# A change to a kernel

A Trainium2 kernel in Tile. Each change is traced through the code before it is run; then its result is given, and at the end why.

## The inputs

From the reference program:

~~~python
D_MODEL = 1024
BATCH = 1
SEQ = 256
DEPTH = 2
GRID_W = 64
HEAD_DIM = 64
A_Q_HEADS = 8
A_KV_HEADS = 2
A_GROUP = A_Q_HEADS // A_KV_HEADS
B_HEADS = 4
B_V_DIM = 2 * HEAD_DIM
A_WIDTH = A_Q_HEADS * HEAD_DIM
B_WIDTH = B_HEADS * B_V_DIM
A_Q_COLS = A_Q_HEADS * HEAD_DIM
A_KV_COLS = A_KV_HEADS * HEAD_DIM
B_QK_COLS = 2 * B_HEADS * HEAD_DIM
B_V_COLS = B_HEADS * B_V_DIM
IN_COLS = A_Q_COLS + 2 * A_KV_COLS + 2 * B_QK_COLS + B_V_COLS
N_BRANCH = 2
D_FF = 2816
Q_BLOCK = 128
ROPE_THETA = 10000.0
ROPE_AXIS_DIM = HEAD_DIM // 2
N_ADA = 9
EPS = 1e-6
CTX_LEN = 256
MIX_HALF = D_MODEL // 2
RET_HEADS = 4
RET_DV = MIX_HALF // RET_HEADS
RET_DK = RET_DV // 2
RET_DECAY_BASE = 5
GLA_HEADS = 4
GLA_DV = MIX_HALF // GLA_HEADS
GLA_DK = GLA_DV // 2
GLA_GATE_RANK = 16
GLA_GATE_TAU = 16.0
SCAN_CHUNK = 64
RET_QK = RET_HEADS * RET_DK
RET_V = RET_HEADS * RET_DV
GLA_QK = GLA_HEADS * GLA_DK
GLA_V = GLA_HEADS * GLA_DV
ATT_HEAD_DIM = 64
ATT_Q_HEADS = D_MODEL // ATT_HEAD_DIM
def setup_inputs(seed=0):
    out = dict(first_inputs(seed))
    for name, value in second_inputs(seed + 1).items():
        if name != "x":
            out[name + "_2"] = value
    return out
def setup_inputs(seed=0):
    import zlib
    import numpy as np
    out = dict(_drawn_inputs(seed))
    spreads = {}
    factors = {'ada_b': 4.479,
     'norm_g': 7.278,
     'qk_g': 8.0,
     'lam_p': 8.0,
     'subln_g': 8.0,
     'b_gate': 24.742,
     'final_g': 2.777,
     'ev_gla_gk_b_2': 8.0,
     'ev_gla_norm_g_2': 91.068,
     'od_sink_2': 34.157,
     'ev_ret_theta_2': 6.468}
    for name, (base, spread) in spreads.items():
        noise = np.random.default_rng([zlib.crc32(name.encode()), seed]).standard_normal(out[name].shape)
        drawn = base * np.exp(spread * noise) if base else spread * noise
        out[name] = __import__('jax').numpy.asarray(drawn.astype(out[name].dtype))
    for name, factor in factors.items():
        out[name] = (out[name] * factor).astype(out[name].dtype)
    return out
~~~

## The kernel

This version passes the check below. Parts that the changes do not touch are left out, as marked.

~~~python
import math
from contextlib import ExitStack, contextmanager
import numpy as np
import concourse.bass as bass
import concourse.tile as tile
from concourse import mybir
from concourse._compat import with_exitstack
F32 = mybir.dt.float32
F32R = mybir.dt.float32r
BF16 = mybir.dt.bfloat16
I32 = mybir.dt.int32
AF = mybir.ActivationFunctionType
# ... lines 13 to 15 left out
DRAM = bass.MemoryType.DRAM
P = 128
T = 256
D = 1024
KT = D // P
FF = 2816
# ... lines 22 to 28 stand in the diff
    inv = (f(1.0) / (f(10000.0) ** (np.arange(0, 32, 2, dtype=f) / f(32)))).astype(f)
    def rope(row, col):
        c = np.zeros((T, 64), f)
        s = np.zeros((T, 64), f)
        for sec, pos in enumerate((row, col)):
# ... lines 34 to 39 left out
    def tiles(a):
# ... lines 41 to 45 left out
    s_, t_ = t[:, None], t[None, :]
# ... lines 47 to 77 left out
class Stream:
    def __init__(self, name, nraw, nw, ps_t, ps_n):
        self.name = name
        self.nraw = nraw
        self.nw = nw
        self.ps_t = ps_t
# ... lines 84 to 115 stand in the diff
    load(ident, A["k_f"][:, 0:128])
    identb = tl([P, P], BF16, "identb")
    nc.vector.tensor_copy(identb, ident)
    def const(c0, n, tag):
        t = pl([P, n], F32, tag)
        load(t, A["k_f"][:, c0 : c0 + n])
# ... lines 122 to 131 left out
    nc.gpsimd.memset(ones, 1.0)
    mhalf = tl([P, 16], F32, "mhalf")
    nc.gpsimd.memset(mhalf, -0.5)
    cc = tl([P, 24], F32, "cc")
    load(cc, A["cvec"])
# ... lines 137 to 194 stand in the diff
    def bg(n):
        for _ in range(min(n, len(queue))):
            queue.pop(0)()
    def need(*keys):
        while any(k not in scratch for k in keys):
            queue.pop(0)()
# ... lines 201 to 217 stand in the diff
        nc.scalar.copy(h, src)
        nc.vector.tensor_sub(l, src, h)
        return h, l
    def wload(S, ap, a, b):
        r = tl([P, D], F32, "rawx", X.nraw)
# ... lines 223 to 226 left out
        hv = h[:, : a * b].rearrange("p (a b) -> p a b", a=a)
        lv = l[:, : a * b].rearrange("p (a b) -> p a b", a=a)
# ... lines 229 to 234 left out
        mm(o, lhsT=lh, rhs=rh, start=first, stop=False)
        mm(o, lhsT=lh, rhs=rl, start=False, stop=False)
        mm(o, lhsT=ll, rhs=rh, start=False, stop=last)
    def proj_T(S, nT, W, c0, ps, nk=KT, n=256):
        tr_product(ps, nT, [wcols(S, W, k0, 4, c0, n) for k0 in range(0, nk, 4)], nk, n)
    def tr_product(ps, nT, ws, nk=KT, n=256):
        for b in range(n // P):
            o = ps[:, b * T : b * T + T]
            c = slice(b * P, b * P + P)
            for k in range(nk):
                wh, wl = ws[k // 4]
                nh, nl = nT(k)
                mm3(o, wh[:, k % 4, c], wl[:, k % 4, c], nh, nl, k == 0, k == nk - 1)
    def nat_product(o, nT, ws, t):
        tt = slice(t * P, t * P + P)
        for k in range(KT):
            wh, wl = ws[k // 4]
            nh, nl = nT(k)
            mm3(o, nh[:, tt], nl[:, tt], wh[:, k % 4, :], wl[:, k % 4, :], k == 0, k == KT - 1)
    def proj_N(S, nT, W, c0, outs):
        ws = [wcols(S, W, k0, 4, c0, 256) for k0 in (0, 4)]
        for t in range(2):
            nat_product(outs[t], nT, ws, t)
# ... lines 258 to 274 stand in the diff
        nc.scalar.activation(junk, x, AF.Square, accum_out=ss)
# ... lines 276 to 282 stand in the diff
                c = slice(kg * 512, kg * 512 + 512)
                n = b2()
                if rms:
                    nc.vector.scalar_tensor_tensor(n, xs[t][:, c], r, G[:, c], ALU.mult, ALU.mult)
                else:
# ... lines 288 to 294 stand in the diff
                c = slice(j * 512, j * 512 + 512)
                x = xs[t][:, c]
                tmp = b2()
                nc.vector.tensor_mul(tmp, accs[t][j], gate[:, c])
                if alpha is None:
# ... lines 300 to 303 left out
    def hidden_split(src, scale=None):
        hh, hl = b2(dt=F32R), b2(dt=F32R)
        if scale is None:
            nc.scalar.copy(hh, src)
            nc.vector.tensor_sub(hl, src, hh)
        else:
# ... lines 310 to 317 stand in the diff
            return tiles[k // 2][0][:, c], tiles[k // 2][1][:, c]
        return f
    def down(S, accs, hT, Wd, k0, nk, first, last):
        for k in range(nk):
            wh, wl = wload(S, Wd[(k0 + k) * P : (k0 + k + 1) * P, :].unsqueeze(1), 1, D)
            for t in range(2):
                tt = slice(t * P, t * P + P)
                for j in range(2):
                    c = slice(j * 512, j * 512 + 512)
                    hh, hl = hT(k)
                    mm3(accs[t][j], hh[:, tt], hl[:, tt], wh[:, 0, c], wl[:, 0, c], first and k == 0, last and k == nk - 1)
    def ffn(S, nT, wg, wu, wd, nbg):
        accs = [[bank("acc") for _ in range(2)] for _ in range(2)]
        NP = FF // 256
        for p in range(NP):
            pg = bank("gu")
            proj_T(S, nT, wg, p * 256, pg)
            pu = bank("gu")
            proj_T(S, nT, wu, p * 256, pu)
# ... lines 337 to 349 stand in the diff
        return ap.unsqueeze(2).broadcast_to([P, n, m])
    def bh(ap, n):
        return ap.unsqueeze(1).broadcast_to([P, n, ap.shape[-1]])
    def rope(src, nh, cos, sin, dst3, view):
# ... lines 354 to 359 left out
        for a, b in ((0, 16), (16, 0)):
            sv = sin3[:, :, a : a + 16].unsqueeze(1).broadcast_to([P, nh, 2, 16])
            nc.vector.tensor_mul(d4[:, :, :, a : a + 16], s4[:, :, :, b : b + 16], sv)
        nc.vector.tensor_add(dst3, view(t1), view(t2))
    def mixing(S, l, nT):
# ... lines 365 to 468 left out
        for i, sc in ((0, 0.125), (1, None)):
# ... lines 470 to 483 left out
        for t in range(2):
# ... lines 485 to 515 left out
            for b in range(2):
                pv = pt[:, b * 256 : b * 256 + 256].rearrange("p (b t) -> p b t", b=2)
                hv, lv = [a.rearrange("p (b t) -> p b t", b=2)[:, :, tt] for a in od[b]]
# ... lines 519 to 561 left out
    def layer_norm(S, xs, g, b):
        for t in range(2):
            x = xs[t]
            st = tl([P, 2, 6], F32, "bnst" + S.name, 2)
# ... lines 566 to 573 left out
    def mlp(S, nT, w1, w2):
        accs = [[bank("acc") for _ in range(2)] for _ in range(2)]
        NP = FF2 // 256
        for p in range(NP):
            ps = bank("gu")
            proj_T(S, nT, w1, p * 256, ps)
            hd = b2()
            nc.scalar.activation(hd, ps, AF.Relu)
            nc.scalar.activation(hd, hd, AF.Square)
            down(S, accs, kpairs([hidden_split(hd)]), w2, 2 * p, 2, p == 0, p == NP - 1)
            bg(2)
        return accs
    keep = {}
# ... lines 587 to 593 stand in the diff
        nc.vector.tensor_mul(yy, yy, xx)
        nc.vector.tensor_mul(y2, yy, yy)
        nc.vector.memset(acc, 1.0 / 19)
        for i in range(8, -1, -1):
            nc.vector.tensor_mul(acc, acc, y2)
            nc.vector.tensor_scalar_add(acc, acc, 1.0 / (2 * i + 1))
# ... lines 600 to 606 stand in the diff
        W = A["ev_w_in_2"][0]
        own = n == "c"
        def pr_T(c0):
            ps = bank(S.ps_t)
            proj_T(S, nT, W, c0, ps)
# ... lines 612 to 620 left out
        lgam = keep["lgam"]
# ... lines 622 to 628 left out
        def states(kd, v, tag):
            ps = bank("mi")
            for dr in range(2):
                for p in range(2):
# ... lines 633 to 638 left out
                    c = slice((2 * dr + p) * P, (2 * dr + p) * P + P)
                    for e in range(2):
                        h = 2 * p + e
                        for t in range(2):
                            mm(
# ... lines 644 to 656 stand in the diff
            for b in range(2):
                pg = pr_T(c0 + b * 256)
                g = b2()
                nc.scalar.activation(g, pg, AF.Tanh, scale=0.5)
                nc.vector.scalar_tensor_tensor(g, g, 1.0, pg, ALU.add, ALU.mult)
# ... lines 662 to 668 left out
        with phase_pool("ret" + n):
# ... lines 670 to 685 left out
            if own:
                for dr, ramp in enumerate((ramp_dn, ramp_up)):
                    o = b2()
                    nc.vector.scalar_tensor_tensor(
                        o.rearrange("p (a t) -> p a t", a=2), ka.rearrange("p (a t) -> p a t", a=2), 0.125,
                        powers(ramp, dr, False), ALU.mult, ALU.mult,
                    )
                    kd.append(o)
# ... lines 694 to 700 stand in the diff
                nc.vector.tensor_scalar_mul(d, pn[0], lgam[:, h : h + 1])
                nc.vector.scalar_tensor_tensor(d, pn[1], lgam[:, 4 + h : 5 + h], d, ALU.mult, ALU.add)
                nc.scalar.activation(d, d, AF.Exp)
                r = slice(64 * (h % 2), 64 * (h % 2) + 64)
# ... lines 705 to 714 left out
            for t in range(2):
                pso = bank(S.ps_n)
                for h in range(4):
# ... lines 718 to 724 left out
                    if not own:
                        for dr in range(2):
                            q = (h // 2) * T + t * P
                            mm(o, lhsT=qd[dr][:, q : q + P], rhs=S0[:, dr, h, :], start=False, stop=dr == 1)
# ... lines 729 to 738 stand in the diff
            nc.gpsimd.memset(gkw, 0.0)
            for dr in range(2):
                load(gkw[96 + 16 * dr : 112 + 16 * dr, dr * 256 : dr * 256 + 256], A["ev_gla_gk_w_2"][0, dr])
            gkb = rows_bcast(A["ev_gla_gk_b_2"][0].rearrange("a d -> (a d)"), 512, "gkb")
            ng = pl([P, 1], F32, "glang")
# ... lines 744 to 747 left out
            for k in range(KT):
                nh, nl = nT(k)
# ... lines 750 to 764 left out
            qb = b2()
            nc.scalar.mul(qb, pq, 0.125)
            pk = pr_T(1792)
            kb = b2()
            nc.scalar.copy(kb, pk)
# ... lines 770 to 776 stand in the diff
                tabs = []
                for dr in range(2):
                    E = pl([P, 2, 4, P], F32, "E4", 1)
                    Ei = pl([P, 2, P], F32, "Ei", 1)
# ... lines 781 to 787 stand in the diff
                        nc.scalar.activation(E[:, t, :, :], ps.rearrange("p (m t) -> p m t", m=4), AF.Exp, scale=1.0 / 16)
                        nc.scalar.activation(Ei[:, t, :], ps[:, 0:P], AF.Exp, scale=-1.0 / 16)
                    qdec, kinv, qx, kx = [pl([P, 2, P], F32, nm, 2) for nm in ("qdec", "kinv", "qx", "kx")]
                    kend = pl([P, 2, 64], F32, "kend", 2)
                    cs = slice(64 * dr, 64 * dr + 64)
# ... lines 793 to 798 left out
                    tot = [E[:, t, 2, 127:128] if dr == 0 else E[:, t, 2, 0:1] for t in range(2)]
                    q0 = None
                    if not own:
                        q0 = pl([P, P], F32, "q0", 2)
# ... lines 803 to 808 left out
                for e in range(2):
# ... lines 810 to 812 left out
                    for dr in range(2):
                        qdec, kinv, kend, qx, kx, q0 = tabs[dr]
# ... lines 815 to 823 left out
                    for dr in range(2):
                        qdec, kinv, kend, qx, kx, q0 = tabs[dr]
# ... lines 826 to 828 left out
                    for t in range(2):
# ... lines 830 to 836 left out
                        if not own:
                            for dr in range(2):
                                qdec, kinv, kend, qx, kx, q0 = tabs[dr]
# ... lines 840 to 845 left out
    def window():
# ... lines 847 to 855 left out
        ps = bank("mi")
# ... lines 857 to 861 left out
        ps = bank("mi")
# ... lines 863 to 867 left out
        ps = bank("gu")
# ... lines 869 to 880 left out
        for half in range(2):
# ... lines 882 to 885 left out
            for t in range(2):
# ... lines 887 to 896 left out
                for b in range(2):
                    pv = pt[:, b * 256 : b * 256 + 256].rearrange("p (b t) -> p b t", b=2)
# ... lines 899 to 902 left out
            for e in range(2):
# ... lines 904 to 906 left out
                for gp in range(2):
                    PT = []
                    for g in (2 * gp, 2 * gp + 1):
                        hq = kv * 4 + g
                        pT = pl([P, 4, T], F32, "PT4", 3)
                        for t in range(2):
# ... lines 913 to 932 left out
                            copy = nc.scalar.copy if t == 0 else nc.vector.tensor_copy
# ... lines 934 to 943 left out
        accs = [[bank("acc") for _ in range(2)] for _ in range(2)]
        down(X, accs, kpairs(oT), A["od_w_out_2"][0], 0, KT, True, True)
        return accs
    names = ["sh1", "sc1", "g1", "sh2", "sc2", "g2", "sh3", "sc3", "g3"]
    kinds = {"sh": "sh", "sc": "sc"}
# ... lines 949 to 955 stand in the diff
    for i in range(0, len(seq), 2):
        enqueue_pair(seq[i : i + 2])
    names2 = ["sh1", "sc1", "g1", "sh2", "sc2", "g2"]
    w0, w1 = A["w_mod_2"][0], A["w_mod_2"][1]
    for v, nme in enumerate(names2):
        kind = kinds.get(nme[:2], "gate")
        enqueue_pair([("C" + nme + "_0", w0, A["b_mod_2"][0], v, "c_ctx", kind, None), ("X" + nme + "_0", w0, A["b_mod_2"][0], v, "c_2", kind, None)])
    for v in range(2):
        kind = kinds.get(names2[v][:2], "gate")
        enqueue_pair([("C" + names2[v] + "_1", w1, A["b_mod_2"][1], v, "c_ctx", kind, None), ("X" + names2[v] + "_1", w1, A["b_mod_2"][1], v, "c_2", kind, None)])
    rest = [("X" + names2[v] + "_1", w1, A["b_mod_2"][1], v, "c_2", kinds.get(names2[v][:2], "gate"), None) for v in range(2, 6)]
    enqueue_pair(rest[0:2])
    enqueue_pair(rest[2:4])
    xs = []
    for t in range(2):
# ... lines 971 to 991 stand in the diff
        if l:
            need(f"sh1_{l}", f"sc1_{l}")
            G, SH = mod_get(f"sc1_{l}"), mod_get(f"sh1_{l}")
        nT = modulated(X, xs, G, SH, True)
        accs = ffn(X, nT, A["ffn_wg"][l, 0], A["ffn_wu"][l, 0], A["ffn_wd"][l, 0], 6)
# ... lines 997 to 1000 left out
        nT = modulated(X, xs, mod_get(f"sc2_{l}"), mod_get(f"sh2_{l}"), True)
# ... lines 1002 to 1007 left out
        nT = modulated(X, xs, mod_get(f"sc3_{l}"), mod_get(f"sh3_{l}"), True)
# ... lines 1009 to 1023 left out
    res = {"c": xc, "x": xs}
    for n in ("c", "x"):
        S = streams[n]
        u = n.upper()
        need(u + "sh1_0", u + "sc1_0")
        nT = modulated(S, res[n], mod_get(u + "sc1_0"), mod_get(u + "sh1_0"), False)
# ... lines 1030 to 1037 left out
        nT = modulated(S, res[n], mod_get(u + "sc2_0"), mod_get(u + "sh2_0"), False)
# ... lines 1039 to 1048 left out
    dump("sx1", xs)
    need("Xsh2_1", "Xsc2_1", "Xg2_1")
    nT = modulated(X, xs, mod_get("Xsc2_1"), mod_get("Xsh2_1"), False)
    accs = mlp(X, nT, A["mlp_w1_2"][1], A["mlp_w2_2"][1])
    residual(X, xs, accs, mod_get("Xg2_1"), ALPHA)
# ... lines 1054 to 1059 stand in the diff
        return np.ascontiguousarray(v.reshape(-1, P).T)
    cvec = np.concatenate([columns(a.pop(n)) for n in ("c", "c_2", "c_ctx_2")], axis=1)
    a["cvec"] = np.ascontiguousarray(cvec)
    b = a.pop("b_gate")
    a["bgate_c"] = np.ascontiguousarray(np.stack([columns(b[l]) for l in range(2)]))
# ... lines 1065 to 1070 left out
def kernel(**inputs):
# ... lines 1072 to 1074 left out
    arrays, args = {}, {}
    for name, a in host_arrays(inputs).items():
        arrays[f"in_{name}"] = a
        args[name] = nc.dram_tensor(f"in_{name}", a.shape, mybir.dt.from_np(a.dtype), kind="ExternalInput").ap()
# ... lines 1079 to 1083 left out
~~~

## The check

Each version is built for the chip and then run in the instruction-level simulator with its race detector on. The run must end, and the outputs must be finite and agree with the reference within bounds. A version can fail by a data race, a semaphore race, a deadlock, NaN or inf, wrong values, a read of memory that it has not written, or a refusal by the build. The simulator fills memory that was never written with NaN and refuses most reads of bytes that still belong to an earlier tile. Tile gives a tile its slot at its first write; tiles of one tag take their slots in the order in which the code first writes them, while other ready work may be reordered; a deadlock over slots is found when the kernel is built. The race detector takes semaphore waits and drains, with what follows from them, as order. Queue order serves between TensorE's matmuls and transposes, except in the row-tile case below; on another engine it does not order a compute instruction's write after an earlier compute instruction's read, whatever the distance. It also counts as data races, when nothing orders them, two engines on one PSUM bank and 32-partition quadrant, reads included; two matmuls from different row tiles of one tiling mode into one bank and quadrant; and two Pool instructions in which different Q7 cores both read or both write the same 16 partitions, the cores being counted from each operand's start partition. A wait on an engine's compute instruction covers its earlier compute instructions. Most reads of SBUF or PSUM bytes last written under another tensor's name are refused, padding included.

## Change 1, to the kernel above

~~~diff
--- before.py
+++ after.py
@@ -22,7 +22,371 @@
 FF2 = 4096
 ALPHA = 4.0 ** 0.25
 NEG = -1.0e30
-B2_BUFS = 28
+B2_BUFS = 14
+B2R_BUFS = 26
+F4_BUFS = 7
+SIZES = {16: 24, 128: 6, 256: 8, 512: 0, 1024: 0}
+VERBOSE = False
+class Op:
+    __slots__ = ("eng", "fns", "dur", "nbytes", "deps", "succ", "allocs", "tiles", "prio", "idx", "table", "acc")
+class Plan:
+    ENGINES = ("PE", "ACT", "DVE", "POOL", "SP")
+    SETS = {AF.Silu: 1, AF.Tanh: 3, AF.Exp: 2, AF.Ln: 4}
+    MERGE = 1400.0
+    def __init__(self, nc, sb, ps):
+        self.nc = nc
+        self.pools = {False: sb, True: ps}
+        self.bufs = {}
+        self.slots = {}
+        self.base = {}
+        self.slot_of = {}
+        self.count = 0
+        self.ops = []
+        self.tag_of = {}
+        self.first = {}
+        self.hist = {}
+        for attr, eng in (("tensor", "PE"), ("scalar", "ACT"), ("vector", "DVE"), ("gpsimd", "POOL"), ("sync", "SP")):
+            setattr(self, attr, _Engine(self, getattr(nc, attr), eng))
+    def tile(self, tag, cols, dt, bufs):
+        if tag not in self.bufs:
+            pool = self.pools[tag in PSUM_TAGS]
+            self.bufs[tag] = bufs
+            self.slots[tag] = [pool.tile([P, cols], dt, name=f"{tag}{i}", tag=f"{tag}{i}") for i in range(bufs)]
+            self.base[self.slots[tag][0].tensor.name] = tag
+        self.count += 1
+        self.tag_of[self.count] = tag
+        return bass.AP(self.slots[tag][0].tensor, self.count * P * cols, [[cols, P], [1, cols]])
+    def dram(self, t):
+        self.tag_of[t.tensor.name] = "dram"
+        return t
+    def which(self, ap):
+        name = ap.tensor.name
+        if name in self.base:
+            return ap.offset // (P * ap.tensor.shape[1])
+        return name if name in self.tag_of else None
+    def placed(self, ap):
+        name = ap.tensor.name
+        if name not in self.base:
+            return ap
+        row = ap.tensor.shape[1]
+        t, offset = divmod(ap.offset, P * row)
+        return bass.AP(self.slots[self.base[name]][self.slot_of[t]].tensor, offset, ap.ap)
+    @staticmethod
+    def region(ap):
+        row = ap.tensor.shape[1]
+        dims = list(ap.ap)
+        p0, c0 = divmod(ap.offset % (P * row), row)
+        n = dims[0][1]
+        step = dims[0][0] // row if n > 1 else 1
+        p1 = p0 + (n - 1) * max(step, 1) + 1
+        mask, width = 1, 1
+        for st, cnt in sorted((d for d in dims[1:] if d[0] and d[1] > 1), key=lambda d: d[0]):
+            if st == width and mask == (1 << width) - 1:
+                mask = (1 << (width * cnt)) - 1
+            else:
+                m = 0
+                for i in range(cnt):
+                    m |= mask << (st * i)
+                mask = m
+            width += st * (cnt - 1)
+        return p0, p1, mask << c0
+    def record(self, eng, fn, outs, ins, dur, nbytes=0, table=0):
+        acc = []
+        for aps, wr in ((ins, False), (outs, True)):
+            for ap in aps:
+                name = self.which(ap)
+                if name is None:
+                    continue
+                tag = self.tag_of[name]
+                if tag in PSUM_TAGS or tag == "dram":
+                    acc.append((name, wr, 0, P, 1))
+                else:
+                    acc.append((name, wr, *self.region(ap)))
+        last = self.ops[-1] if self.ops else None
+        merge = (
+            eng == "PE" and last is not None and last.eng == "PE" and last.dur + dur <= self.MERGE
+            and {a[0] for a in acc if a[1]} == {a[0] for a in last.acc if a[1]}
+        )
+        if merge:
+            op = last
+            op.fns.append(fn)
+            op.dur += dur
+        else:
+            op = Op()
+            op.eng, op.fns, op.dur, op.nbytes, op.table = eng, [fn], dur, nbytes, table
+            op.deps, op.succ, op.allocs, op.tiles, op.acc = set(), [], [], set(), []
+            op.idx = len(self.ops)
+            self.ops.append(op)
+        i = op.idx
+        for name, wr, p0, p1, m in acc:
+            h = self.hist.setdefault(name, [])
+            for j, w2, q0, q1, m2 in h:
+                if j != i and (wr or w2) and p0 < q1 and q0 < p1 and m & m2:
+                    op.deps.add(j)
+            if wr and name not in self.first:
+                self.first[name] = i
+                op.allocs.append(name)
+            elif self.first.get(name, i) != i:
+                op.deps.add(self.first[name])
+            op.tiles.add(name)
+        for a in acc:
+            h = self.hist[a[0]]
+            e = (i, *a[1:])
+            if e not in h[-4:]:
+                if a[1]:
+                    h[:] = [x for x in h if not (a[2] <= x[2] and x[3] <= a[3] and (x[4] & ~a[4]) == 0 and x[0] != i)]
+                h.append(e)
+        op.acc.extend(acc)
+    def levels(self):
+        ops = self.ops
+        for op in ops:
+            for d in op.deps:
+                ops[d].succ.append(op.idx)
+        for op in reversed(ops):
+            best = 0.0
+            for s in op.succ:
+                o = ops[s]
+                best = max(best, o.prio + (60.0 if o.eng != op.eng else 0.0))
+            op.prio = best + op.dur + (LATENCY + op.nbytes / DMA_RATE if op.nbytes else 0.0)
+    def need(self):
+        last = {}
+        for op in self.ops:
+            for n in op.tiles:
+                last[n] = op.idx
+        ends = {}
+        for n, i in last.items():
+            ends.setdefault(i, []).append(n)
+        live, peak = {}, {}
+        for op in self.ops:
+            for n in op.allocs:
+                t = self.tag_of[n]
+                live[t] = live.get(t, 0) + 1
+                peak[t] = max(peak.get(t, 0), live[t])
+            for n in ends.get(op.idx, ()):
+                live[self.tag_of[n]] -= 1
+        return peak
+    def schedule(self, verbose=False):
+        import heapq
+        ops = self.ops
+        self.levels()
+        peak = self.need()
+        for t, n in peak.items():
+            if t in self.bufs and n > self.bufs[t]:
+                raise ValueError(f"tag {t}: the program takes {n} slots of {self.bufs[t]}")
+        users = {}
+        for op in ops:
+            for n in op.tiles:
+                users[n] = users.get(n, 0) + 1
+        free = {t: list(range(n)) for t, n in self.bufs.items()}
+        pend = {t: [] for t in self.bufs}
+        for op in reversed(ops):
+            for n in op.allocs:
+                if self.tag_of[n] in pend:
+                    pend[self.tag_of[n]].append(n)
+        allocated = set()
+        ahead = {t: 0 for t in self.bufs}
+        ahead_set = {t: set() for t in self.bufs}
+        ndep = [len(op.deps) for op in ops]
+        ready_t = [0.0] * len(ops)
+        ready = {e: {} for e in self.ENGINES}
+        waiting = {e: [] for e in self.ENGINES}
+        avail = {e: 0.0 for e in self.ENGINES}
+        busy = {e: 0.0 for e in self.ENGINES}
+        dma_free = 0.0
+        seq = []
+        table = 0
+        def put(op):
+            heapq.heappush(waiting[op.eng], (ready_t[op.idx], op.idx))
+        def admit(e, t):
+            w = waiting[e]
+            while w and w[0][0] <= t:
+                _, i = heapq.heappop(w)
+                op = ops[i]
+                key = tuple(sorted(self.tag_of[n] for n in op.allocs if self.tag_of[n] in self.bufs))
+                heapq.heappush(ready[e].setdefault(key, []), (-op.prio, i))
+        def can(op):
+            for n in op.allocs:
+                t = self.tag_of[n]
+                if t not in free:
+                    continue
+                if not free[t]:
+                    return False
+                p = pend[t]
+                while p and p[-1] in allocated:
+                    p.pop()
+                if p and p[-1] != n and ahead[t] >= self.bufs[t] - peak[t]:
+                    return False
+            return True
+        def take(op):
+            for n in op.allocs:
+                allocated.add(n)
+                t = self.tag_of[n]
+                if t not in free:
+                    continue
+                self.slot_of[n] = free[t].pop(0)
+                p = pend[t]
+                while p and p[-1] in allocated:
+                    m = p.pop()
+                    if m in ahead_set[t]:
+                        ahead_set[t].discard(m)
+                        ahead[t] -= 1
+                if p and n in p:
+                    ahead[t] += 1
+                    ahead_set[t].add(n)
+        for op in ops:
+            if not ndep[op.idx]:
+                put(op)
+        events = [0.0]
+        done = []
+        n = 0
+        while n < len(ops):
+            if not events:
+                stuck = {e: [(k, h[0]) for k, h in ready[e].items() if h] for e in self.ENGINES}
+                raise ValueError(f"the slots do not suffice: {stuck} {free}")
+            t = heapq.heappop(events)
+            while events and events[0] <= t:
+                heapq.heappop(events)
+            while done and done[0][0] <= t:
+                _, i = heapq.heappop(done)
+                for name in ops[i].tiles:
+                    users[name] -= 1
+                    if not users[name] and self.tag_of[name] in free:
+                        free[self.tag_of[name]].append(self.slot_of[name])
+            progress = True
+            while progress:
+                progress = False
+                for e in self.ENGINES:
+                    if avail[e] > t:
+                        continue
+                    admit(e, t)
+                    best = None
+                    for key, h in ready[e].items():
+                        if not h:
+                            continue
+                        cand = h[0] if can(ops[h[0][1]]) else None
+                        if cand is None and key:
+                            for c in sorted(h)[:12]:
+                                if can(ops[c[1]]):
+                                    cand = c
+                                    break
+                            if cand is None:
+                                for c in h:
+                                    if any(pend[self.tag_of[m]] and pend[self.tag_of[m]][-1] == m for m in ops[c[1]].allocs if self.tag_of[m] in free) and can(ops[c[1]]):
+                                        cand = c
+                                        break
+                        if cand is not None and (best is None or cand < best[0]):
+                            best = (cand, key)
+                    if best is None:
+                        if waiting[e]:
+                            heapq.heappush(events, waiting[e][0][0])
+                        continue
+                    (pr, i), key = best
+                    h = ready[e][key]
+                    if h[0] == (pr, i):
+                        heapq.heappop(h)
+                    else:
+                        h.remove((pr, i))
+                        heapq.heapify(h)
+                    op = ops[i]
+                    take(op)
+                    dur = op.dur
+                    if e == "ACT" and op.table and op.table != table and not (op.table == 3 and table in (1, 2)):
+                        dur += 1300.0
+                        table = op.table if op.table != 3 else 2
+                    end = t + dur
+                    avail[e] = end
+                    busy[e] += dur
+                    fin = end
+                    if op.nbytes:
+                        s = max(end + 500.0, dma_free)
+                        dma_free = s + op.nbytes / DMA_RATE
+                        fin = dma_free + LATENCY
+                    seq.append(i)
+                    n += 1
+                    heapq.heappush(events, end)
+                    heapq.heappush(events, fin)
+                    heapq.heappush(done, (fin, i))
+                    for sx in op.succ:
+                        o = ops[sx]
+                        lat = 60.0 if o.eng != e or op.nbytes else 0.0
+                        ready_t[sx] = max(ready_t[sx], fin + lat)
+                        ndep[sx] -= 1
+                        if not ndep[sx]:
+                            put(o)
+                    progress = True
+        self.predicted = max(x for x in avail.values())
+        self.busy = busy
+        if verbose:
+            print("predicted", self.predicted / 1e3, {e: round(b / 1e3) for e, b in busy.items()}, "peak", peak)
+        return seq
+    def emit(self, tc, verbose=False):
+        seq = self.schedule(verbose)
+        with tc.manual_schedule():
+            for i in seq:
+                for fn in self.ops[i].fns:
+                    fn()
+class _Engine:
+    def __init__(self, plan, engine, name):
+        self.plan, self.engine, self.name = plan, engine, name
+    def __getattr__(self, what):
+        f = getattr(self.engine, what)
+        plan, eng = self.plan, self.name
+        def call(*args, **kw):
+            allargs = list(args) + [kw[k] for k in kw]
+            is_ap = [a for a in allargs if isinstance(a, bass.AP)]
+            out = args[0]
+            outs = [out]
+            if kw.get("accum_out") is not None:
+                outs.append(kw["accum_out"])
+            ins = [a for a in is_ap if all(a is not o for o in outs)]
+            if what == "copy_predicated" or (what == "matmul" and not kw.get("start", True)):
+                ins.append(out)
+            n = 1
+            for s in out.shape[1:]:
+                n *= s
+            nbytes, table = 0, 0
+            if what == "dma_start":
+                tot = 1
+                for s in out.shape:
+                    tot *= s
+                dur, nbytes = 60.0, tot * 4
+            elif what == "matmul":
+                l, r = kw["lhsT"], kw["rhs"]
+                m = l.shape[-1]
+                if r.dtype == F32:
+                    full = max(214.0 if l.shape[0] * m > 4096 else 150.0, 1.676 * n)
+                    dur = full * {64: 0.565, 32: 0.272}.get(m, 1.0) if n >= 256 else full
+                else:
+                    dur = max(107.0 if r.dtype == F32R else 60.0, 0.423 * n)
+            elif what == "transpose":
+                dur = 110.0
+            elif eng == "ACT":
+                dur = 190.0 + 0.833 * n
+                for k in ("bias", "scale"):
+                    if isinstance(kw.get(k), bass.AP):
+                        dur += 45.0
+                fn = args[2] if len(args) > 2 else kw.get("func")
+                table = plan.SETS.get(fn, 0) if what == "activation" else 0
+            elif eng == "DVE":
+                if what in ("tensor_reduce", "reduce_sum", "bn_stats"):
+                    i = args[1]
+                    n = 1
+                    for s in i.shape[1:]:
+                        n *= s
+                fast = what in ("tensor_copy", "tensor_scalar", "tensor_scalar_mul", "tensor_scalar_add", "memset") and all(
+                    plan.tag_of.get(plan.which(a)) not in PSUM_TAGS for a in is_ap
+                )
+                dur = 70.0 + (0.52 if fast else 1.042) * n
+            else:
+                dur = 250.0 + (140.0 if what == "tensor_tensor" else 1.0) * n
+            def issue():
+                put = lambda a: plan.placed(a) if isinstance(a, bass.AP) else a
+                f(*[put(a) for a in args], **{k: put(a) for k, a in kw.items()})
+            plan.record(eng, issue, outs, ins, dur, nbytes, table)
+        return call
+DMA_RATE = 345.0
+LATENCY = 1700.0
+PSUM_TAGS = ("acc", "gu", "mi")
 def shape_constants():
     f = np.float32
     t = np.arange(T)
@@ -84,32 +448,55 @@
         self.ps_n = ps_n
 @with_exitstack
 def two_blocks_kernel(ctx: ExitStack, tc: tile.TileContext, A: dict, out: bass.AP, dumps=None):
-    nc = tc.nc
-    mm = nc.tensor.matmul
     sb = ctx.enter_context(tc.tile_pool(name="sb", bufs=1))
     psp = ctx.enter_context(tc.tile_pool(name="ps", bufs=1, space=PSUM))
     drp = ctx.enter_context(tc.tile_pool(name="dr", bufs=1, space=DRAM))
+    nc = Plan(tc.nc, sb, psp)
+    mm = nc.tensor.matmul
     PS_BUFS = {"acc": 4, "gu": 2, "mi": 2}
     phase = []
-    def tl(shape, dt=F32, tag=None, bufs=1):
-        return sb.tile(list(shape), dt, name=tag, tag=tag, bufs=bufs)
-    def pl(shape, dt=F32, tag=None, bufs=1):
-        return phase[-1].tile(list(shape), dt, name=tag, tag=tag, bufs=bufs)
+    def shaped(t, shape):
+        n = 1
+        for x in shape[1:]:
+            n *= x
+        v = t[:, :n]
+        if len(shape) == 3:
+            v = v.rearrange("p (a b) -> p a b", a=shape[1])
+        elif len(shape) == 4:
+            v = v.rearrange("p (a b c) -> p a b c", a=shape[1], b=shape[2])
+        elif len(shape) == 5:
+            v = v.rearrange("p (a b c d) -> p a b c d", a=shape[1], b=shape[2], c=shape[3])
+        return v
+    def tl(shape, dt=F32, tag=None, nb=1):
+        n = 1
+        for x in shape[1:]:
+            n *= x
+        return shaped(nc.tile(tag, n, dt, nb), shape)
+    def pl(shape, dt=F32, tag=None, nb=1):
+        n = 1
+        for x in shape[1:]:
+            n *= x
+        if dt == BF16:
+            return shaped(nc.tile("pb", 512, dt, 3), shape)
+        size = next(z for z in SIZES if z >= n)
+        if size == 512:
+            return shaped(b2(dt), shape)
+        k = "r" if dt == F32R else "i" if dt == I32 else ""
+        if size == 1024:
+            return shaped(nc.tile("f4", 1024, dt, F4_BUFS), shape)
+        return shaped(nc.tile(f"p{k}{size}", size, dt, SIZES[size] if k == "" else {"r256": 2, "i256": 1}[f"{k}{size}"]), shape)
     @contextmanager
     def phase_pool(name):
-        with tc.tile_pool(name=name, bufs=1) as pool:
-            phase.append(pool)
-            yield
-            phase.pop()
+        yield
     def bank(tag):
-        return psp.tile([P, 512], F32, name=tag, tag=tag, bufs=PS_BUFS[tag])
+        return nc.tile(tag, 512, F32, PS_BUFS[tag])
     def load(dst, src):
         nc.sync.dma_start(dst, src)
     def dump(name, ap_list):
         if dumps and name in dumps:
             for i, a in enumerate(ap_list):
                 nc.sync.dma_start(dumps[name][i], a)
-    X = Stream("x", 5, 4, "gu", "acc")
+    X = Stream("x", 6, 4, "gu", "acc")
     C = Stream("c", 4, 3, "gu", "acc")
     streams = {"x": X, "c": C}
     ident = tl([P, P], F32, "ident")
@@ -137,58 +524,58 @@
     sc_all = tl([P, 24], F32, "sc_all")
     nc.scalar.activation(sc_all, cc, AF.Silu)
     cvec = {n: sc_all[:, 8 * i : 8 * i + 8] for i, n in enumerate(("c", "c_2", "c_ctx"))}
-    zb = tl([P, D], F32, "zb")
-    nc.gpsimd.memset(zb, 0.0)
+    def f4():
+        return nc.tile("f4", 1024, F32, F4_BUFS)
     def b2(dt=F32):
-        return sb.tile([P, 1024 if dt == BF16 else 512], dt, name="b2", tag="b2", bufs=B2_BUFS)
+        if dt == BF16:
+            return nc.tile("junk", 1024, dt, 1)
+        return nc.tile("b2r" if dt == F32R else "b2", 512, dt, B2R_BUFS if dt == F32R else B2_BUFS)
     scratch = {}
     def mod_rows(W, b, v, cvs, tag="macc"):
-        z = zb
         res = {}
         def unit(k):
-            if k == 0:
-                load(z[0:1, :], b[v * D : (v + 1) * D].unsqueeze(0))
-            w = tl([P, D], F32, "rawm", 2)
+            w = tl([P, D], F32, "rawx", X.nraw)
             load(w, W[k * P : (k + 1) * P, v * D : (v + 1) * D])
             for c in cvs:
                 if k == 0:
-                    res[c] = tl([P, D], F32, tag, 2)
-                nc.vector.scalar_tensor_tensor(
-                    res[c], w, cvec[c][:, k : k + 1], z if k == 0 else res[c], ALU.mult, ALU.add
-                )
+                    res[c] = f4()
+                    nc.vector.tensor_scalar_mul(res[c], w, cvec[c][:, 0:1])
+                else:
+                    nc.vector.scalar_tensor_tensor(res[c], w, cvec[c][:, k : k + 1], res[c], ALU.mult, ALU.add)
         return res, [lambda k=k: unit(k) for k in range(KT)]
     def mod_pair(items):
         ps = bank("mi")
-        for i, (key, acc, kind, g) in enumerate(items):
+        for i, (key, acc, b, kind, g) in enumerate(items):
             for j in range(2):
                 q = 32 * (2 * i + j)
                 mm(ps[q : q + 32, :], lhsT=ones[:, 0:32], rhs=acc[:, j * 512 : j * 512 + 512], start=True, stop=True)
-        row = b2()
-        for i, (key, acc, kind, g) in enumerate(items):
+        row, br = b2(), b2()
+        def rows(dst, v, i):
+            for j in range(2):
+                q = 64 * i + 32 * j
+                load(dst[q : q + 32, :], v[j * 512 : j * 512 + 512].partition_broadcast(32))
+        for i, (key, acc, b, kind, g) in enumerate(items):
             p = slice(64 * i, 64 * i + 64)
-            if kind == "sc" and g is not None:
-                gr = b2()
-                for j in range(2):
-                    q = 64 * i + 32 * j
-                    load(gr[q : q + 32, :], g[j * 512 : j * 512 + 512].partition_broadcast(32))
-                nc.vector.scalar_tensor_tensor(row[p, :], ps[p, :], 1.0, gr[p, :], ALU.add, ALU.mult)
-            elif kind == "sc":
-                nc.vector.tensor_scalar_add(row[p, :], ps[p, :], 1.0)
-            elif kind == "half":
-                nc.scalar.mul(row[p, :], ps[p, :], 0.5)
+            rows(br, b, i)
+            if kind == "sc":
+                nc.vector.scalar_tensor_tensor(row[p, :], ps[p, :], 1.0, br[p, :], ALU.add, ALU.add)
+                if g is not None:
+                    gr = b2()
+                    rows(gr, g, i)
+                    nc.vector.tensor_mul(row[p, :], row[p, :], gr[p, :])
             else:
-                nc.scalar.copy(row[p, :], ps[p, :])
-            d = drp.tile([1, D], F32, name="mod_" + key, tag="mod_" + key)
+                nc.vector.tensor_add(row[p, :], ps[p, :], br[p, :])
+            d = nc.dram(drp.tile([1, D], F32, name="mod_" + key, tag="mod_" + key))
             for j in range(2):
                 q = 64 * i + 32 * j
                 nc.sync.dma_start(d[:, j * 512 : j * 512 + 512], row[q : q + 1, :])
             scratch[key] = d
-    def mod_get(key, tag="mod", bufs=3):
-        t = tl([P, D], F32, tag, bufs)
+    def mod_get(key):
+        t = f4()
         load(t, scratch[key][0, :].partition_broadcast(P))
         return t
     def mod_row(ap):
-        t = tl([P, D], F32, "mod", 3)
+        t = f4()
         load(t, ap.partition_broadcast(P))
         return t
     queue = []
@@ -201,17 +588,18 @@
     def enqueue_pair(specs):
         accs = []
         s0, s1 = specs
+        bias = [s[2][s[3] * D : (s[3] + 1) * D] for s in specs]
         if s0[1] is s1[1] and s0[3] == s1[3]:
             res, units = mod_rows(s0[1], s0[2], s0[3], [s0[4], s1[4]])
             queue.extend(units)
-            queue.append(lambda: mod_pair([(s[0], res[s[4]], s[5], s[6]) for s in specs]))
+            queue.append(lambda: mod_pair([(s[0], res[s[4]], bias[i], s[5], s[6]) for i, s in enumerate(specs)]))
         else:
             both = []
             for s in specs:
                 res, units = mod_rows(s[1], s[2], s[3], [s[4]])
                 both.append(res)
                 queue.extend(units)
-            queue.append(lambda: mod_pair([(s[0], both[i][s[4]], s[5], s[6]) for i, s in enumerate(specs)]))
+            queue.append(lambda: mod_pair([(s[0], both[i][s[4]], bias[i], s[5], s[6]) for i, s in enumerate(specs)]))
     def split(src, shape, tag, bufs):
         h = tl(shape, F32R, tag + "h", bufs)
         l = tl(shape, F32R, tag + "l", bufs)
@@ -258,17 +646,15 @@
     def pow_rsqrt(dst, src, n, scale, eps):
         nc.vector.tensor_scalar(dst, src, scale, eps, ALU.mult, ALU.add)
         nc.gpsimd.tensor_tensor(dst, dst, mhalf[:, 0:n], ALU.pow)
-    def new_T(S, tag):
-        return tl([P, KT, T], F32R, tag + "h"), tl([P, KT, T], F32R, tag + "l")
     def transpose4(S, nT, src, kg, t):
-        nh, nl = nT
         ps = bank(S.ps_t)
         for k in range(4):
             nc.tensor.transpose(ps[:, k * P : k * P + P], src[:, k * P : k * P + P], ident)
-        pv = ps.rearrange("p (k t) -> p k t", k=4)
-        hv = nh[:, kg * 4 : kg * 4 + 4, t * P : t * P + P]
-        nc.scalar.copy(hv, pv)
-        nc.vector.tensor_sub(nl[:, kg * 4 : kg * 4 + 4, t * P : t * P + P], pv, hv)
+        for i in range(2):
+            pv = ps[:, i * T : i * T + T].rearrange("p (k t) -> p k t", k=2)
+            hv, lv = [a.rearrange("p (k t) -> p k t", k=2)[:, :, t * P : t * P + P] for a in nT[2 * kg + i]]
+            nc.scalar.copy(hv, pv)
+            nc.vector.tensor_sub(lv, pv, hv)
     def rms_rstd(S, x, eps=1e-6):
         junk = b2(dt=BF16)
         ss = tl([P, 1], F32, "ss" + S.name, 4)
@@ -276,7 +662,7 @@
         pow_rsqrt(ss, ss, 1, 1.0 / D, eps)
         return ss
     def modulated(S, xs, G, SH, rms):
-        nT = new_T(S, "nT")
+        nT = [(b2(dt=F32R), b2(dt=F32R)) for _ in range(4)]
         for t in range(2):
             r = rms_rstd(S, xs[t]) if rms else None
             for kg in range(2):
@@ -288,7 +674,7 @@
                     nc.vector.tensor_mul(n, xs[t][:, c], G[:, c])
                 nc.vector.tensor_add(n, n, SH[:, c])
                 transpose4(S, nT, n, kg, t)
-        return kview(nT)
+        return kpairs(nT)
     def residual(S, xs, accs, gate, alpha=None):
         for t in range(2):
             for j in range(2):
@@ -310,8 +696,6 @@
             nc.scalar.mul(hh, src, scale)
             nc.vector.scalar_tensor_tensor(hl, src, scale, hh, ALU.mult, ALU.subtract)
         return hh, hl
-    def kview(nT):
-        return lambda k: (nT[0][:, k, :], nT[1][:, k, :])
     def kpairs(tiles):
         def f(k):
             c = slice((k % 2) * T, (k % 2) * T + T)
@@ -337,13 +721,13 @@
             sg, hd = b2(), b2()
             nc.scalar.activation(sg, pg, AF.Silu)
             nc.vector.tensor_mul(hd, sg, pu)
-            hh, hl = hidden_split(hd)
+            hh, hl = hidden_split(hd, 0.5)
             hT = lambda k: (hh[:, k * T : k * T + T], hl[:, k * T : k * T + T])
             down(S, accs, hT, wd, 2 * p, 2, p == 0, p == NP - 1)
             bg(nbg)
         return accs
-    def rows_bcast(ap, n, tag, bufs=1):
-        t = pl([P, n], F32, tag, bufs)
+    def rows_bcast(ap, n, tag):
+        t = pl([P, n], F32, tag)
         load(t, ap.partition_broadcast(P))
         return t
     def b3(ap, n, m):
@@ -587,7 +971,8 @@
     def decays():
         lgam = tl([P, 12], F32, "lgam")
         load(lgam, A["theta_c"])
-        xx, yy, y2, acc, m = [tl([P, 12], F32, f"lg{i}") for i in range(5)]
+        xx, yy, y2, acc = [tl([P, 12], F32, f"lg{i}") for i in range(4)]
+        m = tl([P, 12], I32, "lgm")
         nc.scalar.activation(xx, lgam, AF.Exp)
         nc.vector.tensor_scalar(yy, xx, -1.0, 2.0, ALU.mult, ALU.add)
         nc.vector.reciprocal(yy, yy)
@@ -600,7 +985,7 @@
         nc.vector.scalar_tensor_tensor(acc, acc, -2.0, yy, ALU.mult, ALU.mult)
         nc.scalar.activation(lgam, xx, AF.Ln, bias=1.0, scale=-1.0)
         nc.vector.tensor_scalar(m, xx, 0.5, None, ALU.is_le)
-        nc.vector.copy_predicated(lgam, m.bitcast(I32), acc)
+        nc.vector.copy_predicated(lgam, m, acc)
         keep["lgam"] = lgam
     def retention_gla(n, nT):
         S = streams[n]
@@ -644,13 +1029,18 @@
                                 ps[64 * e : 64 * e + 64, c], lhsT=kn[:, t * P + 64 * e : t * P + 64 * e + 64],
                                 rhs=v[t][:, h * P : h * P + P], start=t == 0, stop=t == 1,
                             )
-            st = tl([P, 2, 4, P], F32, tag)
-            nc.gpsimd.memset(st, 0.0)
-            pv = ps.rearrange("p (r a c) -> p r a c", r=2, a=2)
+            st = tl([P, 512], F32, tag)
+            nc.scalar.copy(st, ps)
+            return st
+        def padded(st):
+            z = f4().rearrange("p (r h c) -> p r h c", r=2, h=4)
+            nc.gpsimd.memset(z, 0.0)
+            sv = st.rearrange("p (r a c) -> p r a c", r=2, a=2)
             for e in range(2):
                 r = slice(64 * e, 64 * e + 64)
-                nc.scalar.copy(st.rearrange("p r (a e) c -> p r a e c", e=2)[r, :, :, e, :], pv[r])
-            return st
+                for dr in range(2):
+                    nc.scalar.copy(z[r, dr].rearrange("p (a e) c -> p a e c", e=2)[:, :, e, :], sv[r, dr])
+            return z
         y = []
         def finish(po, c0, scale):
             ons = [head_rms(S, po[t], 4) for t in range(2)]
@@ -694,7 +1084,7 @@
             va = pr_N(512)
             if own:
                 keep["S0r"] = states(kd, va, "S0r")
-            S0 = keep["S0r"]
+            S0 = None if own else padded(keep["S0r"])
             Ms = []
             for h in range(4):
                 d = pl([P, 2 * T], F32, "DT", 2)
@@ -729,10 +1119,11 @@
                 po.append(pso)
             finish(po, 1024, 0.5)
         with phase_pool("gla" + n):
-            masks = pl([P, 1024], F32R, "k_cums")
+            masks = [b2(dt=F32R), b2(dt=F32R)]
             mr = tl([P, D], F32, "rawx", X.nraw)
             load(mr, A["k_cums"])
-            nc.vector.tensor_copy(masks, mr)
+            for dr in range(2):
+                nc.vector.tensor_copy(masks[dr], mr[:, dr * 512 : dr * 512 + 512])
             le = pl([P, 256], I32, "k_le")
             load(le, A["k_le"])
             gkw = pl([P, 512], F32, "gkw")
@@ -770,7 +1161,7 @@
             vb = pr_N(2048)
             kd = [b2(), b2()] if own else None
             po = [bank(S.ps_n) for _ in range(2)]
-            S0 = None if own else keep["S0g"]
+            S0 = None if own else padded(keep["S0g"])
             for p in range(2):
                 q3 = qb[:, p * T : p * T + T].rearrange("p (t c) -> p t c", t=2)
                 k3 = kb[:, p * T : p * T + T].rearrange("p (t c) -> p t c", t=2)
@@ -781,7 +1172,7 @@
                     for t in range(2):
                         ps = bank(S.ps_t)
                         c = slice(dr * 256 + p * P, dr * 256 + p * P + P)
-                        mk = masks[:, dr * 512 : dr * 512 + 512]
+                        mk = masks[dr]
                         lh, ll = las[t]
                         mm(ps, lhsT=lh[:, c], rhs=mk, start=True, stop=False)
                         mm(ps, lhsT=ll[:, c], rhs=mk, start=False, stop=True)
@@ -949,7 +1340,7 @@
     seq = []
     for l in range(2):
         for v, nme in enumerate(names):
-            kind = kinds.get(nme[:2], "gate" if nme == "g2" else "half")
+            kind = kinds.get(nme[:2], "gate")
             row = A["norm_g"][l, int(nme[-1]) - 1] if kind == "sc" else None
             seq.append((f"{nme}_{l}", A["ada_w"][l], A["ada_b"][l], v, "c", kind, row))
     first, seq = seq[:2], seq[2:]
@@ -971,21 +1362,23 @@
         x = tl([P, D], F32, "resx", 2)
         load(x, A["x"][0, t * P : t * P + P, :])
         xs.append(x)
-    gb0 = tl([P, D], F32, "mod", 3)
-    load(gb0, A["norm_g"][0, 0].partition_broadcast(P))
+    gb0 = mod_row(A["norm_g"][0, 0])
     made = []
     for key, W, b, v, c, kind, row in first:
         res, units = mod_rows(W, b, v, [c])
         for u in units:
             u()
-        t_ = tl([P, D], F32, "mod", 3)
+        t_ = f4()
+        br = mod_row(b[v * D : (v + 1) * D])
         for j in range(2):
+            cs = slice(j * 512, j * 512 + 512)
             ps = bank("mi")
             mm(ps, lhsT=ones, rhs=res[c][:, j * 512 : j * 512 + 512], start=True, stop=True)
             if kind == "sc":
-                nc.vector.scalar_tensor_tensor(t_[:, j * 512 : j * 512 + 512], ps, 1.0, gb0[:, j * 512 : j * 512 + 512], ALU.add, ALU.mult)
+                nc.vector.scalar_tensor_tensor(t_[:, cs], ps, 1.0, br[:, cs], ALU.add, ALU.add)
+                nc.vector.tensor_mul(t_[:, cs], t_[:, cs], gb0[:, cs])
             else:
-                nc.scalar.copy(t_[:, j * 512 : j * 512 + 512], ps)
+                nc.vector.tensor_add(t_[:, cs], ps, br[:, cs])
         made.append(t_)
     SH, G = made
     for l in range(2):
@@ -1054,6 +1447,7 @@
     layer_norm(X, xs, mod_row(A["ln_g_2"][1, 1]), mod_row(A["ln_b_2"][1, 1]))
     for t in range(2):
         nc.sync.dma_start(out[0, t * P : t * P + P, :], xs[t])
+    nc.emit(tc, VERBOSE)
 def host_arrays(inputs):
     a = {n: np.ascontiguousarray(v) for n, v in inputs.items()}
     def columns(v):
~~~

### Trace

1. Hunks in diff order.
 - Constants and `Plan`/`_Engine`: instructions are recorded, list-scheduled with slots chosen by the plan, then issued under `tc.manual_schedule()`.
 - Tile helpers: `tl`, `pl`, `bank` take slots from the plan; `phase_pool` becomes empty; `X` goes to 6 raw buffers.
 - Modulation: `zb` disappears, the accumulators move to `f4`, the bias is added after the ones-matmul, and kind "half" is dropped.
 - `new_T`, `kview` and `transpose4` become four pairs of `b2r` tiles.
 - `ffn` passes 0.5 to `hidden_split`.
 - `decays` writes an I32 mask.
 - `states` keeps a compact [P,512] tile, and `padded` expands it.
 - GLA masks become two 512-column tiles.
 - The first modulation, and a final `nc.emit`.

2. Does a virtual tile resolve to the right slot? `tile()` returns `offset = count * P * cols` on slot 0's tensor. `which` divides by `P * row`. For b2, cols is 512, so tile 40 starts at 40·65536, and a slice [64:128, 256:512] adds 64·512+256 = 33024, below 65536. `divmod` in `placed` gives tile 40 and remainder 33024, then swaps in `slots[tag][slot_of[t]].tensor`. This needs one width per tag. `pl` forces that through `SIZES`, and the visible `tl` tags ("rawx", "resx", "S0r") each keep one width. The widths of left-out `tl` calls are not printed.

3. Can `region` miss an overlap? Take `z[64:128, dr]` split by e=1: dims are [1024,64], [256,2], [1,128]. Step 1 gives a 128-bit mask and width 128. Step 256 differs from 128, so the mask is OR-ed at 0 and 256, then shifted by c0 = dr·512+128. Partitions are 64 to 128. This is exact. A zero step is skipped, which is right for broadcasts. PSUM and scratch DRAM use the whole tile. No overlap is lost.

4. Are in-place reads lost? `ins` drops arguments that are the same object as the output, as in `tensor_tensor(dst, dst, mhalf[:, 0:n], ...)`. The output is still recorded as a write, and a write depends on earlier overlapping reads and writes, so the earlier producer is a dependency. `copy_predicated` and `start=False` matmuls add the output to `ins`. `accum_out` joins `outs`.

5. Does pruning the history drop an order? A write removes entries it wholly covers, but its own `deps.add(j)` loop ran first over those entries. A later access depends on the covering write, which already depends on them. Partial writes leave the others in place. Merging happens only with `self.ops[-1]`, so a merged operation cannot depend on something recorded between its parts; all its dependencies have lower indices. No cycle arises.

6. Can a slot be handed on too early? `take` pops a slot at issue; a slot returns after all `users` have finished in the modelled time, and the next owner stands later in `seq`. So emitted order is: last use of the old tile, then first write of the new. The model's durations may be wrong on the machine, but each slot is one real tile under its own tag, and Tile derives the write-after-read wait from the emitted accesses. A wrong duration costs time only. Each real slot tile has its own tag with one buffer and is requested once, so Tile never waits for a slot release. `seq` respects all `deps`, so program order contains no backward wait.

7. Scratch DRAM: two stores to `d`, then a broadcast load. `nc.dram` puts the name in `tag_of`; the load's source is found by name and depends on both stores, since each store records the whole tile. `need()` runs `mod_pair` before `mod_get` indexes `scratch`. The read after the write is ordered in the plan, and Tile adds the semaphore.

8. Modulation values. Formerly row 0 of `zb` held the bias, and the ones-matmul summed it in. Now k=0 is `tensor_scalar_mul(res[c], w, cvec[c][:, 0:1])`, k=1..7 accumulate, and the bias is added on the row. For "sc": (ps+1)+br, then times gr, equals (1+sum+b)·g. For i=0, j=1, q=32: `br[32:64]` holds columns 512 to 1023 of the bias, matching `ps[32:64]`. For i=1, j=1, q=96, likewise. All 128 rows of `row` and `br` are written before the reads of p. Inputs `row[p]` and `gr[p]` start at 0 or at 64 together, so the two SBUF inputs share a quadrant. The four matmuls hit four quadrants of one bank as column tiles, each with its own zero region. `bias[i]`, `res` and `both` are locals of the call, so the lambdas capture the right ones.

9. Is the factor 0.5 lost? Previously g1 and g3 were "half" and g2 a "gate". Now all gates are whole and `hidden_split(hd, 0.5)` gives hh = 0.5·hd and hl = 0.5·hd − hh through the existing scaled branch. `down` is linear, so `ffn` output is halved. The visible `ffn` call precedes the sh2 modulation, so it goes with g1. The call for g3 is in left-out lines, though the sh3 modulation leads to it; `mlp` keeps scale None. The factor is preserved where it can be read.

10. `transpose4`: kg=1, i=1 takes `ps[:, 256:512]`, blocks k=6 and 7, into pair `nT[3]`. `kpairs` reads `tiles[7 // 2]`= pair 3, columns 256 to 512. For t=1 the view's slice 128:256 fills the second half of each block. The parts of the eight tiles that a product reads are written before it reads them. The ACT copy of i=1 and the DVE subtraction of i=0 read the same bank; the plan orders reads against reads nowhere. Is that a bank conflict? Tile's same-bank tracking between two engines inserts the wait. That `manual_schedule` retains this tracking is not printed, but nothing in the code takes it away.

11. `states`/`padded`: `st` is (r a c). `z[r, dr]` viewed as p a e c at e receives `sv[r, dr]` with shape [64,2,128] on both sides, so head 2a+e holds a nonzero half at partitions 64e, as the old copy did. `memset(z)` writes every byte first, and the copies overlap it, so they follow. `states` copies the whole bank: dr, p, e cover 512 columns on both halves. `None if own` agrees with the readers under `if not own`.

12. `decays`: `m` is I32; `is_le` converts 1.0 to 1 and the mask stays nonzero where true. Masks: `masks[dr]` is the former slice `dr*512`, written from `mr` on DVE and read as a F32R operand of 512 columns, one bank. Both hold.

13. Do slot counts suffice? For p256 with 8 slots, dr=0 leaves qdec, kinv, qx, kx; dr=1 adds Ei and four more. If Ei's last reader is the kinv product, then 4+1+2=7, Ei ends, and qx, kx bring 8. The products are in left-out lines, so the order is unseen. For f4 at the start: gb0, SH, res, t_, br is 5 of 7. Peaks of b2 (14) and b2r (26) depend on left-out bodies. `schedule` raises when they fall short, so the failure would be a refused build, not a race.

14. SBUF space: b2/b2r 28+52 KiB against 56; nT −16; rawm folded into rawx −4 net; f4 28 against macc, mod and zb 24; states −4; phase pools of roughly 25 replaced by about 18 of small pools. The net is near zero. The full total cannot be formed.

15. Names: `bufs` of `tl`/`pl` became `nb`, and every printed call is positional. `zb`, `kview`, `new_T` have no printed reader left. Left-out lines could hold one.

16. Weighing: no certain fault follows from the printed lines. Uncertain are hidden slot peaks and keyword uses, both ending in a refusal, met before any run. The riskiest new access is reuse of a slot by the plan; `seq` puts the new write after the last use, and Tile adds the wait. The forecast is a pass.

Verdict before the run: it passes the check (chance of passing: 69 in 100).

### Result

The version passed the check.

## Why change 1 passed

A near version produced NaN or inf:

~~~text
NonfiniteError: bnstx0_261 has 512 nonfinite elements, 33.33333333333333%
~~~

From that version to this one:

~~~diff
--- before.py
+++ after.py
@@ -127,4 +127,6 @@
                 self.first[name] = i
                 op.allocs.append(name)
+            elif self.first.get(name, i) != i:
+                op.deps.add(self.first[name])
             op.tiles.add(name)
         for a in acc:
~~~

The easiest break lies in slot ownership. A tile gets its slot when the operation holding it in `op.allocs` is issued, and `can` checks only those allocations. A later operation that writes a different part of the same SBUF tile shares no bytes with the first, so the overlap test in `record` gives no edge. Printed cases are `br[0:32]` and `br[32:64]` in `mod_pair`, and the t=0 and t=1 halves in `transpose4`.

`elif self.first.get(name, i) != i:` with `op.deps.add(self.first[name])` supplies the edge: every access follows the operation that takes the slot, hence follows the release of the earlier owner.

The near version lacks just those two lines. `slot_of` is complete before `emit` issues the first operation, so an early access would be placed without complaint into a slot that another tile may still own; tiles can then overwrite each other. Its message reports `bnstx0_261` with 512 nonfinite elements: 128·12 is 1536, and a third is as much as four of twelve columns. That would fit statistics of one 512-column half already bad, with two of its six columns finite, so the damage may have begun upstream. The message names no pair, nor how a wrong value became nonfinite. The rule comes from the code; the two-version diff ties it to the message.

On a chip. No chip run of this version is shown, and a pass in the simulator leaves that open.

The trace in hindsight. The forecast was right. Step 6 came nearest: it tied a tile's first write to the release of its slot, but never showed that the tile's other writes come after that first write, and the first-writer edge is mentioned nowhere. Step 3 checked overlaps only, while the danger lies in parts that do not overlap. Step 16 rests on step 6 and so inherits the gap.

One sentence of step 8 is too wide: it has all 128 rows of `row` and `br` written before the reads of p, but in the loop of `mod_pair` rows 64 to 127 are written in the second pass, after the first pass has read rows 0 to 63. Each read still follows the writes of its own rows, so nothing hangs on it.

The pass settles the doubts of steps 13, 14 and 15 on slot peaks, space and keyword names, and step 10's on bank tracking under `manual_schedule` in the simulator. Steps 2, 9, 13 and 15 leaned in part on left-out lines.

To carry over. Where a hand-written scheduler gives a tile its slot at its first write, check that every other access to the tile, including writes to disjoint parts, depends on that first writer; byte overlap alone does not give this edge.
